# A change to a kernel

A Trainium2 kernel in raw Bass. Each change is traced through the code before it is run; then its result is given, and at the end why.

## The inputs

From the reference program:

~~~python
D_MODEL = 1024
BATCH = 1
SEQ = 256
DEPTH = 2
GRID_W = 64
CTX_LEN = 256
BLOCK = 128
EPS = 1e-6
ROPE_THETA = 10000.0
A_HEADS = 8
A_KV_HEADS = 2
A_HEAD_DIM = 128
A_Q = A_HEADS * A_HEAD_DIM
A_KV = A_KV_HEADS * A_HEAD_DIM
B_WIDTH = 512
B_CONV = 31
EVEN_IN = A_Q + 2 * A_KV + 2 * B_WIDTH
EVEN_OUT = A_Q + B_WIDTH
C_HEADS = 16
C_KV_HEADS = 2
C_HEAD_DIM = 64
C_WINDOW = 128
C_Q = C_HEADS * C_HEAD_DIM
C_KV = C_KV_HEADS * C_HEAD_DIM
D_INNER = 1024
D_HEAD_DIM = 64
D_HEADS = D_INNER // D_HEAD_DIM
D_STATE = 128
D_GROUPS = 2
D_CONV = 5
D_CHUNK = 128
D_XBC = D_INNER + 2 * D_GROUPS * D_STATE
ODD_CTX_LO = C_Q
ODD_CTX_HI = C_Q + 2 * C_KV + D_XBC + 2 * D_HEADS
ODD_IN = ODD_CTX_HI + D_INNER
ODD_OUT = C_Q + D_INNER
FFN_HIDDEN = -(-8 * D_MODEL // (3 * 256)) * 256
kernel_name = 'hybrid_prefix_diffusion_trunk'
~~~

The reference program's inputs, by name, type and shape:

~~~text
x: float32 [1, 256, 1024]
c: float32 [1, 1024]
ctx: float32 [1, 256, 1024]
c_ctx: float32 [1024]
mod_w: float32 [2, 1024, 6144]
mod_b: float32 [2, 6144]
norm1_g: float32 [2, 1024]
norm2_g: float32 [2, 1024]
ffn_w_in: float32 [2, 1024, 5632]
ffn_w_out: float32 [2, 2816, 1024]
ev_w_in: float32 [1, 1024, 2560]
ev_w_out: float32 [1, 1536, 1024]
ev_q_g: float32 [1, 128]
ev_k_g: float32 [1, 128]
ev_dw_w: float32 [1, 31, 512]
ev_dw_b: float32 [1, 512]
ev_cn_g: float32 [1, 512]
ev_cn_b: float32 [1, 512]
od_w_in: float32 [1, 1024, 3872]
od_w_out: float32 [1, 2048, 1024]
od_q_g: float32 [1, 64]
od_k_g: float32 [1, 64]
od_sink: float32 [1, 16]
od_conv_w: float32 [1, 5, 1536]
od_conv_b: float32 [1, 1536]
od_dt_bias: float32 [1, 2, 16]
od_A_log: float32 [1, 2, 16]
od_D: float32 [1, 16]
od_gnorm_g: float32 [1, 1024]
~~~

## The kernel

This version passes the check below. Parts that the changes do not touch are left out, as marked.

~~~python
import math
from contextlib import ExitStack
import numpy as np
import concourse.bass as bass
from concourse import mybir
F32 = mybir.dt.float32
F32R = mybir.dt.float32r
BF16 = mybir.dt.bfloat16
ALU = mybir.AluOpType
ACT = mybir.ActivationFunctionType
AX = mybir.AxisListType
P = 128
D = 1024
KD = D // P
LAT = 256
CTX = 256
T = LAT + CTX
TT = T // P
LT = LAT // P
DEPTH = 2
EPS = 1e-6
GRID_W = 64
# ... lines 23 to 25 left out
BT = B_WIDTH // P
C_HEADS, C_HD, C_WINDOW = 16, 64, 128
S_HEADS, S_HD, S_STATE, S_GROUPS, S_CONV = 16, 64, 128, 2, 5
# ... lines 29 to 33 left out
RAW_SLOTS = 4
MOD_COLS = 2048
NEG = -1e30
CONST_COLS = {}
# ... lines 38 to 42 left out
        CONST_COLS[name] = (at, n)
        at += n
    return at
CONST_N = _const_layout()
def _rope(head_dim):
    rows = LAT // GRID_W
    row = np.repeat(np.arange(rows), GRID_W).astype(np.float32)
    col = np.tile(np.arange(GRID_W), rows).astype(np.float32)
# ... lines 51 to 93 left out
DWW = 240
# ... lines 95 to 98 left out
        self.eng, self.sem, self.n = eng, sem, 0
# ... lines 100 to 109 left out
def build_trunk(nc, a, out):
    with ExitStack() as ctx:
# ... lines 112 to 124 left out
        def view(name, shape, offset, dtype=F32):
            return nc.alloc_sbuf_tensor_at(name, [P] + list(shape), dtype, offset=offset)
        r_x, r_h, r_big = region(KD * T * 4), region(2 * KD * T * 4), region(2 * 12 * T * 4)
        r_raw, r_split = region(RAW_SLOTS * 8192), region(4 * 8192)
        r_const, r_misc = region(CONST_N * 4), region(29632)
        X = view("X", [KD, T], r_x)
# ... lines 131 to 139 left out
        const = view("const", [CONST_N], r_const)
# ... lines 141 to 149 left out
        identB = view("identB", [P], region(256), BF16)
        maskB = view("maskB", [2, P], region(512), BF16)
# ... lines 152 to 187 left out
        dts = view("dts", [8, TT * 32], r_misc + 24576)
        dt_, da = dts[:, 6, :], dts[:, 7, :]
        XB = view("XB", [XBC_T, 2, LAT + S_CONV - 1], r_big)
        r_xc = r_big + 24960
        XC = view("XC", [10, T], r_xc)
        Cc = view("Cc", [S_GROUPS, LAT], r_xc + 10 * T * 4)
        HF = view("HF", [2, KD, T], r_h)
        XS = [HF[:, t // 2, 4 * (t % 2):4 * (t % 2) + 4, LAT:T] for t in range(TT)]
        XDT = [[HF[:, c, 4 * d:4 * d + 4, 0:LAT] for d in range(2)] for c in range(LT)]
        state = view("state", [4, 2, 512], r_big)
        Btok = view("Btok", [TT, S_GROUPS * S_STATE], r_big + 12288)
        XW = view("XW", [2, S_INNER], r_big + 16384)
        Cd = view("Cd", [4, 512], r_big + 16384)
        Dcol = view("Dcol", [KD], region(32))
# ... lines 202 to 215 stand in the diff
        f_gate = view("f_gate", [2, T], r_misc)
        f_h = view("f_h", [2, T], r_misc + 4096)
        otile = view("otile", [LT, D], r_h)
        def cst(name, lo=0, hi=None, p0=0, p1=P):
            s, n = CONST_COLS[name]
            return const[p0:p1, s + lo:s + (n if hi is None else hi)]
        acc = psum("acc", [P, 4, 512])
        pmod = psum("pmod", [P, 512])
        p5 = psum("p5", [P, 512])
        p67 = psum("p67", [P, 2, 512])
        p6, p7 = p67[:, 0, :], p67[:, 1, :]
        sbank = [acc[:, 0, :], acc[:, 1, :], p7[:, :]]
        po = [p5, p6]
        stbank = [acc[:, 0, :], acc[:, 1, :], acc[:, 2, :], acc[:, 3, :], p5[:, :], p6[:, :], pmod[:, :], p7[:, :]]
        S = {}
        def s(name):
            if name not in S:
                S[name] = sem(name)
            return S[name]
        raw_loaded = [s(f"raw_loaded{i}") for i in range(RAW_SLOTS)]
        hi_split, lo_split, block_done = s("hi_split"), s("lo_split"), s("block_done")
# ... lines 237 to 254 left out
        for n, (_, src, col) in enumerate(blocksA):
# ... lines 256 to 264 left out
        NW = lambda: sum(i[0] == "w" for i in stream)
# ... lines 266 to 277 left out
        stream += [("w", src, 0, KD, col, 32 if kind == "dt" else BC) for kind, src, col in blocksC]
        C_OUT = NW()
# ... lines 280 to 282 left out
            stream += [("mod", 1, j, k) for k in range(KD)]
        stream += od_out_blocks[1:]
# ... lines 285 to 291 stand in the diff
        w_index = {r: n for n, r in enumerate(w_raw)}
        m_index = {r: n for n, r in enumerate(m_raw)}
# ... lines 294 to 308 left out
        def small_rows(eng, part):
            for slot, r0, n, src in VECTORS[part::2]:
                eng.dma_start(vrow[r0:r0 + n, slot, :], src).then_inc(s("small_loaded"), 16)
# ... lines 312 to 316 left out
        def _(sp):
            for t in range(0, TT, LT):
                src = (a["x"] if t < LT else a["ctx"])[0]
                sp.dma_start(xin[:, t:t + LT, :], src.rearrange("(t p) d -> p t d", p=P)).then_inc(s("x_loaded"), 16)
# ... lines 321 to 329 left out
            def load(r):
                item = stream[r]
                free(r)
                if item[0] == "mod":
                    _, l, j, k = item
# ... lines 335 to 337 left out
                else:
                    _, src, k0, kt, col, cols = item
# ... lines 340 to 363 left out
            for r in range(FF[0][0]):
                if r == KD + 2:
                    first = sum(CONST_COLS["spread"])
                    sp.dma_start(const[:, first:], a["const"][:, first:]).then_inc(s("tables_loaded"), 16)
# ... lines 368 to 379 left out
            for half in range(2):
                for c in range(LT):
                    sp.wait_ge(*((s("out_first"), c + 1) if half == 0 else (s(f"out_ready{c}"), 1)))
                    cols = slice(512 * half, 512 * half + 512)
                    sp.dma_start(out[0, c * P:(c + 1) * P, cols], otile[:, c, cols]).then_inc(s("out_stored"), 16)
            sp.wait_ge(s("out_stored"), 16 * 2 * LT)
        def splitters(eng, kind):
            def split(w, it=None):
# ... lines 388 to 390 left out
                if kind == "hi":
                    eng.wait_ge(raw_loaded[r % RAW_SLOTS], at(16 * (r // RAW_SLOTS + 1), it, 16))
                    if w >= 2:
                        eng.wait_ge(block_done, at(w - 1, it, 4))
                    nc.scalar.activation(w_hi[:, w % 2, 0:n], raw[:, r % RAW_SLOTS, 0:n], ACT.Copy).then_inc(hi_split, 1)
                else:
                    eng.wait_ge(hi_split, at(w + 1, it, 4))
                    nc.vector.tensor_tensor(w_lo[:, w % 2, 0:n], raw[:, r % RAW_SLOTS, 0:n],
                                            w_hi[:, w % 2, 0:n].bitcast(F32), ALU.subtract).then_inc(lo_split, 1)
            return split
        def conv_C(i):
            if i < 10:
                return (XC[:, i, :].rearrange("p (s t) -> p s t", s=2), lambda tap: XB[:, i, :, tap:tap + LAT])
            return Cc[:, i - 10, :], lambda tap: XB[:, i, 0, tap:tap + LAT]
        XS_BANK = (p5, pmod, p5, pmod, p7, p5, pmod, p7)
# ... lines 406 to 417 stand in the diff
            return vec[:, CVW + XBC_T * tap + i:CVW + XBC_T * tap + i + 1]
        reads = {"act": 0, "dve": 0}
        A_READS, C_READS = [], []
        for kind, _, _ in blocksA:
# ... lines 422 to 437 left out
        for kind, _, _ in blocksC:
# ... lines 439 to 445 left out
        def _(pool):
            step = Chain(pool, s("pool_step"))
            nc.gpsimd.memset(U[:, :, :, :], 0.0).then_inc(s("pads_A"), 1)
            def norm_lo(n, t):
                for f in range(KD):
# ... lines 451 to 455 left out
                    nc.gpsimd.tensor_tensor(Hlo[:, f, 0:t], n_h[:, f % 4, 0:t], Hhi[:, f, 0:t].bitcast(F32),
                                            ALU.subtract).then_inc(s("h_lo"), 1)
# ... lines 458 to 464 left out
            for i in range(8, XBC_T):
# ... lines 466 to 469 left out
                for tap in range(1, S_CONV):
                    step(nc.gpsimd.tensor_scalar(z, src(tap), cvw(tap, i), 0.0, ALU.mult, ALU.add))
                    ins = nc.gpsimd.tensor_tensor(o, o, z, ALU.add)
                    if tap < S_CONV - 1:
# ... lines 474 to 494 stand in the diff
            step = Chain(act, s("act_step"))
            split = splitters(act, "hi")
            A = nc.scalar.activation
            first = sum(CONST_COLS["spread"])
            act.dma_start(const[:, 0:first], a["const"][:, 0:first]).then_inc(s("const_loaded"), 16)
# ... lines 500 to 504 left out
            def square(n, f, t, updates=0):
# ... lines 506 to 509 left out
                A(n_sq[:, f % 2, 0:t], X[:, f, 0:t], ACT.Square).then_inc(s("sq_ready"), 1)
            for f in range(1, KD, 2):
                act.wait_ge(s("xT_done"), f + 1)
                A(X[:, f, :], acc[:, f % 4, :], ACT.Copy).then_inc(s("xT_act"), 1)
# ... lines 514 to 522 left out
            def norm(n, t, block):
                root(n, t)
                split(block)
                for f in range(KD):
                    act.wait_ge(s("h_ready"), KD * n + f + 1)
                    A(Hhi[:, f, 0:t], n_h[:, f % 4, 0:t], ACT.Copy).then_inc(s("h_hi"), 1)
            root(0, T)
            split(0)
            for f in range(KD):
                act.wait_ge(s("h_ready"), f + 1)
                A(Hhi[:, f, :], n_h[:, f % 4, :], ACT.Copy).then_inc(s("h_hi"), 1)
            nk = 0
            for n, (kind, _, _) in enumerate(blocksA):
                split(n + 1)
                lo = 2 * (n % 2)
                if kind in ("g", "k", "q"):
                    act.wait_ge(block_done, n + 1)
                if kind == "g":
                    A(sgate[:, n:n + 2, :], acc[:, lo:lo + 2, :], ACT.Sigmoid).then_inc(read_act, 1)
# ... lines 542 to 551 left out
                if nk == 2 and kind == "q":
                    act.wait_ge(s("aux_done"), 1)
                    for h in range(A_KV):
                        A(krt[:, h, :], (p5, p7)[h][:, :], ACT.Sqrt, scale=1.0 / A_HD, bias=epsc[:, 0:1])\
                            .then_inc(s("krt_ready"), 1)
# ... lines 557 to 559 left out
            def attention(layer, units, O_hi, tile_units, pr, prT, nk_of, qcol, at_end, sink=None, between=None):
                n0 = layer * 32
                def out_hi(tile):
                    act.wait_ge(s("pv_done"), n0 + tile_units * (tile + 1))
                    w = tile_units * P if layer == 0 else LAT
                    A(O_hi[:, tile, 0:w], po[tile % 2][:, 0:w], ACT.Copy).then_inc(s("o_hi"), 1)
                def exp(u):
# ... lines 567 to 573 left out
                    if sink is not None:
                        A(sm[:, u % 3, 3:4], sink(u), ACT.Exp, bias=sm[:, u % 3, 1:2]).then_inc(s("sink_done"), 1)
# ... lines 576 to 624 left out
            def ffn(l, t):
                w = FF[l][1]
                for half, nt in enumerate(HALF):
# ... lines 628 to 632 left out
                    def up(w, q, it, pair, per, hcol):
                        split(w + q + 2, it)
                        act.wait_ge(read_dve, at(FFN_READS[l][2 * half]["dve"] + pair + 1, it, per))
                        A(hcol, f_h[:, :, 0:t], ACT.Copy).then_inc(s("hid_hi_done"), 1)
# ... lines 637 to 666 left out
            def xs_copy(k):
                act.wait_ge(s("xsT_done"), k + 1)
                A(xs_half(k), XS_BANK[k][:, :].rearrange("p (b n) -> p b n", b=2), ACT.Copy).then_inc(s("xs_act"), 1)
            for n, (kind, _, _) in enumerate(blocksC):
# ... lines 671 to 673 left out
                if n == 4:
# ... lines 675 to 678 left out
                    A(dts[:, 2, 0:32], ALOG, ACT.Exp).then_inc(s("spexp_ready"), 1)
# ... lines 680 to 690 left out
                act.wait_ge(block_done, w + n + 1)
                if kind == "x":
# ... lines 693 to 703 left out
                    else:
                        A(XB[:, 10:12, 0, 2:2 + LAT], acc[:, lo:lo + 2, 0:LAT], ACT.Copy).then_inc(read_act, 1)
                elif kind == "dt":
                    A(dtT[0:32, :], acc[0:32, lo, :], ACT.Copy).then_inc(read_act, 1)
                elif kind == "kv":
                    step(A(sqK, acc[:, lo, :].rearrange("p (s t) -> p s t", s=2), ACT.Square))
                    step(A(Kc[:, :], acc[:, lo, :], ACT.Copy, scale=vec[:, CKG:CKG + 1]))
                    A(vT[:, :], acc[:, lo + 1, :], ACT.Copy).then_inc(read_act, 1)
                elif kind == "q":
                    if nq >= 2:
                        act.wait_ge(s("aux_done"), 5 + nq)
                    step(A(sqQ[nq % 2], acc[:, lo:lo + 2, 0:LAT], ACT.Square))
                    A(Q[:, 2 * nq:2 * nq + 2, :], acc[:, lo:lo + 2, 0:LAT], ACT.Copy, scale=vec[:, CQG:CQG + 1])\
                        .then_inc(read_act, 1)
                    if nq == 0:
                        act.wait_ge(s("aux_done"), 6)
                        A(kroot, p5[:, :].rearrange("p (s t) -> p s t", s=2), ACT.Sqrt, scale=1.0 / C_HD, bias=epsc[:, 0:1])\
                            .then_inc(s("krt_ready"), 1)
                        act.wait_ge(s("vT_done"), 1)
# ... lines 723 to 730 stand in the diff
                    f = 2 * (n - 12)
                    A(Z[:, f:f + 2, :], acc[:, lo:lo + 2, 0:LAT], ACT.Silu).then_inc(read_act, 1)
            for k in range(4):
                act.wait_ge(s("xw_used"), (2, 2, 5, 5)[k])
                A(state[:, k // 2 * 2, k % 2, :], stbank[k // 2 * 4 + k % 2], ACT.Copy).then_inc(s("state_act"), 1)
            act.wait_ge(s("xw_used"), 6)
            def square_y(b):
                for f in (2 * b, 2 * b + 1):
                    act.wait_ge(s("yg_ready"), f + 1)
# ... lines 740 to 751 stand in the diff
            act.wait_ge(s("qsc_copied"), 1)
            A(qsc[:, 0:LT, :], qsc[:, 0:LT, :], ACT.Sqrt, scale=1.0 / C_HD, bias=epsc[:, 0:1]).then_inc(s("qsc_root"), 1)
            act.wait_ge(s("ssy_mm"), KD)
            A(yrs[:, :], pmod[:, 0:LAT], ACT.Sqrt, scale=1.0 / S_INNER, bias=epsc[:, 0:1]).then_inc(s("yrt_ready"), 1)
            def gated_hi(p):
                if 1 <= p <= 4:
                    for f in (2 * p - 2, 2 * p - 1):
                        act.wait_ge(s("yn_C"), f + 1)
                        A(mixC_hi[:, 8 + f, :], yN[:, f, :], ACT.Copy).then_inc(s("mixC_hi_done"), 1)
            def exp_pair(p):
# ... lines 762 to 770 left out
                A(smC[:, p % 3, 3, :], smC[:, p % 3, 7, :], ACT.Exp).then_inc(s("sinkC_done"), 1)
            def out_hi_C(tile):
                act.wait_ge(s("pvC_done"), 2 * tile + 2)
                A(mixC_hi[:, tile, :], p5[:, 0:LAT], ACT.Copy).then_inc(s("o_hi"), 1)
            exp_pair(0)
            for p in range(PAIRS):
# ... lines 777 to 781 left out
                A(probTC[:, p % 2, :, :], p67[:, :, :], ACT.Copy).then_inc(s("pTC_copied"), 1)
# ... lines 783 to 790 left out
            act.wait_ge(s("oT_done1"), 4 * LT)
            A(otile[:, 1, 512:1024], OUT_BANK[1][1][:, :], ACT.Copy).then_inc(s("out_ready1"), 1)
        @block.vector
        def _(dve):
# ... lines 795 to 801 left out
            for f in range(0, KD, 2):
                dve.wait_ge(s("xT_done"), f + 1)
                V_.tensor_copy(X[:, f, :], acc[:, f % 4, :]).then_inc(s("xT_dve"), 1)
            GROUPS = [(l, j) for l in range(DEPTH) for j in range(3)]
            def mod_copy(n):
                dve.wait_ge(mod_used, KD * (n + 1))
                V_.tensor_copy(modc[:, :], pmod[:, :]).then_inc(s("modc_ready"), 1)
# ... lines 809 to 875 left out
            def conv_taps(n):
                for _ in range(min(n, len(taps))):
# ... lines 878 to 882 left out
                    else:
                        dve.wait_ge(s("conv_dve"), tile_count[i])
                        col = vec[:, DWW + tap * BT + i:DWW + tap * BT + i + 1]
# ... lines 886 to 935 left out
            def attention(layer, O_hi, O_lo, pr, nk_of, qcol, at_end, sink=None, between=None):
# ... lines 937 to 967 left out
                def out_lo(tile):
                    dve.wait_ge(s("o_hi"), 8 * layer + tile + 1)
                    w = T if layer == 0 else LAT
                    V_.tensor_tensor(O_lo[:, tile, 0:w], po[tile % 2][:, 0:w], O_hi[:, tile, 0:w].bitcast(F32),
                                     ALU.subtract).then_inc(s("o_lo"), 1)
# ... lines 973 to 994 left out
            def conv_norm():
# ... lines 996 to 1000 left out
                for n, i in enumerate(CONV_ORDER):
                    dve.wait_ge(s("mixA_hi"), n + 1)
                    V_.tensor_tensor(hid_lo[:, 8 + i, :], yz[:, i % 2, :], hid_hi[:, 8 + i, :].bitcast(F32),
                                     ALU.subtract).then_inc(s("mixA_lo"), 1)
            attention(0, hid_hi, hid_lo, prob, lambda u: (0, 4) if u % 4 < 2 else (2, 2),
                      lambda u: qsc[:, u % 4, u // 4:u // 4 + 1], conv_norm, between=conv_centre)
            def update(l, g0, pair, m, t, it=None):
                for i in range(2):
                    for v in range(t // LAT):
# ... lines 1010 to 1012 left out
                        else:
                            xs = X[:, bass.ds(it * 4 + (m + i), 1), cols].rearrange("p a t -> p (a t)")
                            gt = mod[:, l, bass.ds(it * 4 + (g0 + m + i), 1), v:v + 1].rearrange("p a v -> p (a v)")
                        ins = V_.scalar_tensor_tensor(out=xs, in0=acc[:, 2 * pair + i, cols], scalar=gt, in1=xs,
                                                      op0=ALU.mult, op1=ALU.add)
                ins.then_inc(read_dve, 1)
            def out_projection(w, l, t, first=0):
                for n, (pair, _) in enumerate(OUT_ORDER[l]):
                    if n >= first:
                        split(w + n + 1)
                    if n in (2, 3, 5, 7):
                        dve.wait_ge(block_done, w + n + 1)
                        update(l, G1, pair % 2, 2 * pair, t)
# ... lines 1026 to 1031 stand in the diff
                w = FF[l][1]
                hid = sum(HALF) // 2 * l
                for half, nt in enumerate(HALF):
                    R = FFN_READS[l][2 * half]
                    def up(w, q, it, pair, per, hi, lo):
                        split(w + q + 1, it)
                        dve.wait_ge(block_done, at(w + q + 1, it, 4))
                        dve.wait_ge(read_act, at(R["act"] + pair + 1, it, per))
                        V_.tensor_tensor(f_h[:, :, 0:t], acc[:, 2:4, 0:t], f_gate[:, :, 0:t], ALU.mult)\
# ... lines 1041 to 1043 left out
                        V_.tensor_tensor(lo, f_h[:, :, 0:t], hi.bitcast(F32), ALU.subtract).then_inc(s("hid_lo_done"), 1)
# ... lines 1045 to 1056 left out
                    if half == 0:
                        with dve.Fori(0, 2) as it:
                            for q in range(4):
                                split(w + q + 2, it)
                                if q % 2:
                                    dve.wait_ge(block_done, at(w + q + 1, it, 4))
                                    update(l, G2, q // 2, 2 * (q // 2), t, it)
                    else:
                        for q in range(8):
                            if q and (l == 0 or q < 7):
                                split(w + q + 1)
                            if q % 2:
                                dve.wait_ge(block_done, w + q + 1)
                                update(l, G2, (q // 2) % 2, 2 * (q // 2), t)
                            if l == 1 and q == 6:
                                dve.wait_ge(s("oT_done0"), 4 * LT)
# ... lines 1073 to 1077 left out
            def softplus():
# ... lines 1079 to 1091 left out
                V_.scalar_tensor_tensor(out=by_tile(da), in0=by_tile(dt_), scalar=-1.0,
                                        in1=dts[:, 2, 0:32].unsqueeze(1).to_broadcast([P, TT, 32]), op0=ALU.mult,
                                        op1=ALU.mult).then_inc(s("da_ready"), 1)
# ... lines 1095 to 1101 stand in the diff
            def btok_copy(k):
                dve.wait_ge(s("bT_done"), k + 1)
                t = XS_TILES[2 * k]
                V_.tensor_copy(Btok[:, t:t + 2, :], (p6, p5)[k][:, :].rearrange("p (t n) -> p t n", t=2))\
                    .then_inc(s("btok_ready"), 1)
            def xw(n):
                t = SRC[n][0]
# ... lines 1109 to 1115 left out
                V_.tensor_tensor(XW[:, n % 2, :].rearrange("p (b h n) -> p b h n", b=4, h=4), by_head(XS[t]),
                                 head_cols(DW[:, n, :]), ALU.mult).then_inc(s("xw_ready"), 1)
            norm(2, T)
            w = C_IN
            for n, (kind, _, _) in enumerate(blocksC):
                split(w + n + 1)
                if n == 13:
                    dve.wait_ge(s("aux_done"), 10)
                    V_.tensor_copy(qrowC, p7[0:16, 0:LAT]).then_inc(s("qrow_ready"), 1)
# ... lines 1125 to 1143 left out
                if n == 3:
                    dve.wait_ge(s("dtT_done"), 1)
                    dve.wait_ge(s("rows_loaded"), 64)
                    V_.tensor_tensor(dts[:, 0, :].rearrange("p (t h) -> p t h", t=TT),
                                     p7[:, 0:TT * 32].rearrange("p (t h) -> p t h", t=TT),
                                     DTB.unsqueeze(1).to_broadcast([P, TT, 32]), ALU.add).then_inc(s("dt_ready"), 1)
                if n == 6:
                    softplus()
                if n == 8:
                    dve.wait_ge(s("aux_done"), 6)
                    rope(Kc[:, 0:LAT], p6[:, 0:LAT], modc[:, 0:LAT], cst("cosC"), cst("sinC"))
                    dve.wait_ge(s("krt_ready"), 3)
# ... lines 1156 to 1163 left out
                if n in (1, 3, 4, 5):
# ... lines 1165 to 1167 left out
                    for tap in range(S_CONV):
                        for i in (2 * j, 2 * j + 1):
# ... lines 1170 to 1174 left out
                                ins = V_.scalar_tensor_tensor(out=o, in0=src(tap), scalar=cvw(tap, i), in1=o,
                                                              op0=ALU.mult, op1=ALU.add)
                            if tap == S_CONV - 1:
# ... lines 1178 to 1183 stand in the diff
                    rope(Q[:, 2 * nq:2 * nq + 2, :], p6[:, :].rearrange("p (s t) -> p s t", s=2), ropeC, both(cst("cosC")),
                         both(cst("sinC")))
# ... lines 1186 to 1195 stand in the diff
            def join(k, used):
                dve.wait_ge(s("state_act"), 2 * k)
                dve.wait_ge(s("xw_used"), used)
# ... lines 1199 to 1205 stand in the diff
                ins.then_inc(s("state_dve"), 1)
            xw(2)
            xdt(0, 0)
            xw(3)
            xdt(1, 0)
            xw(4)
            join(1, 3)
            xw(5)
# ... lines 1214 to 1229 stand in the diff
                for i in range(2):
                    f = 2 * b + i
                    y = XC[:, f, 0:LAT]
# ... lines 1233 to 1252 stand in the diff
            dve.wait_ge(s("qsc_root"), 2)
            step(V_.reciprocal(qsc[:, 0:LT, :], qsc[:, 0:LT, :]))
            step(V_.tensor_scalar(qsc[:, 0:LT, :], qsc[:, 0:LT, :], C_HD ** -0.5, None, ALU.mult))
            def gated_norm(p):
# ... lines 1257 to 1264 left out
                if 2 <= p < 6:
                    for f in (2 * p - 4, 2 * p - 3):
                        dve.wait_ge(s("mixC_hi_done"), f + 1)
                        V_.tensor_tensor(mixC_lo[:, 8 + f, :], yN[:, f, :], mixC_hi[:, 8 + f, :].bitcast(F32),
                                         ALU.subtract).then_inc(s("mixC_lo_done"), 1)
            def softmax_pairs(v, u):
                if v is not None:
                    tile, t, sv = v // 2, v % 2, smC[:, v % 3, :, :]
# ... lines 1273 to 1286 left out
                if v is not None:
# ... lines 1288 to 1290 left out
                    V_.tensor_scalar(sv[:, 1, :], sv[:, 5, :], -1.0, None, ALU.mult).then_inc(s("nbC_ready"), 1)
# ... lines 1292 to 1319 left out
            dve.wait_ge(s("oT_done1"), 4 * LT)
            V_.tensor_copy(otile[:, 0, 512:1024], OUT_BANK[1][0][:, :]).then_inc(s("out_ready0"), 1)
        @block.tensor
        def _(pe):
            mm = nc.tensor.matmul
            ident = cst("ident")
            def T_(o, x, n=P):
                return nc.tensor.transpose(o, x, cst("ident", 0, n, 0, n))
# ... lines 1328 to 1542 left out
            def out_turn(half):
                for b in range(4):
# ... lines 1545 to 1547 left out
                    for c in range(LT):
                        T_(OUT_BANK[half][c][:, b * P:(b + 1) * P], X[:, f, c * P:(c + 1) * P])\
                            .then_inc(s(f"oT_done{half}"), 1)
            def ffn(l, t):
                w = FF[l][1]
                hid = sum(HALF) // 2 * l
                for half, nt in enumerate(HALF):
# ... lines 1555 to 1557 left out
                    def up_or_gate(w, q, it, pair, per):
# ... lines 1559 to 1562 left out
                        product([acc[:, 2 * side + m, 0:t] for m in range(2)], w_h, w_l, H(t), KD,
                                ready=stream_in(2 * l + 1) if half == 0 and q == 0 else None).then_inc(block_done, 1)
# ... lines 1565 to 1575 left out
                    def ffn_out(w, q, it, per, pair_use):
# ... lines 1577 to 1584 left out
                        product([acc[:, q // 2 % 2 * 2 + m, 0:t] for m in range(2)], w_h, w_l,
                                lambda j: (hid_hi[:, kt * (q % 2) + j, 0:t], hid_lo[:, kt * (q % 2) + j, 0:t]),
                                kt, first=(q % 2 == 0), last=(q % 2 == 1)).then_inc(block_done, 1)
# ... lines 1588 to 1600 left out
            def auxC(m):
                if m == 0:
                    pe.wait_ge(read_act, C_READS[7][1])
                    mm(p5[:, :], cst("pair"), sqK, start=True, stop=True)
                    mm(p6[:, 0:LAT], cst("rotC"), Kc[:, 0:LAT], start=True, stop=True).then_inc(s("aux_done"), 1)
# ... lines 1606 to 1612 left out
                for i in range(2):
                    ins = mm(p6[:, i * LAT:(i + 1) * LAT], cst("rotC"), Q[:, 2 * (m - 1) + i, :], start=True, stop=True)
# ... lines 1615 to 1622 left out
            def b_turn(k):
                pe.wait_ge(s("xc_ready"), XBC_T)
                for b in range(4):
# ... lines 1626 to 1631 stand in the diff
                lo = 2 * (n % 2)
                if n >= 2:
                    who, count = C_READS[n - 2]
# ... lines 1635 to 1637 left out
                if kind == "dt":
                    for k in range(KD):
                        xh, xl = H(T)(k)
                        for p_, (wt, xt) in enumerate(((w_h, xh), (w_h, xl), (w_l, xh))):
                            ins = mm(acc[0:32, lo, :], wt[:, k, :], xt, start=(k == 0 and p_ == 0),
# ... lines 1643 to 1647 left out
                ins.then_inc(block_done, 1)
# ... lines 1649 to 1657 left out
                if n == 8:
                    for t in range(TT):
                        ins = T_(pmod[:, t * P:(t + 1) * P], vT[:, t * P:(t + 1) * P])
                    ins.then_inc(s("vT_done"), 1)
                if n == 9:
                    pe.wait_ge(s("da_ready"), 1)
                    pe.wait_ge(s("v_ready"), 1)
                    da_of = lambda t, d: dts[:, 7, 32 * t + 16 * d:32 * t + 16 * d + 16]
                    for k, parts in enumerate(CUM):
# ... lines 1667 to 1675 stand in the diff
                if n == 13:
                    pe.wait_ge(s("qrow_ready"), 2)
                    pe.wait_ge(s("rope_done"), 10)
                    for t in range(LT):
                        ins = T_(p6[:, 16 * t:16 * t + 16], qrowC[:, t * P:(t + 1) * P], 16)
# ... lines 1681 to 1693 left out
                    pe.wait_ge(s("qsc_copied"), 1)
                    b_turn(0)
            pe.wait_ge(s("xs_act"), 3)
# ... lines 1697 to 1703 stand in the diff
            pe.wait_ge(read_act, after_C_in["act"])
            pe.wait_ge(read_dve, after_C_in["dve"])
            pe.wait_ge(s("btok_ready"), 2)
            for n, (t, k, first, last) in enumerate(((2, 0, 1, 0), (3, 0, 0, 1), (0, 1, 1, 1), (2, 2, 1, 0), (3, 2, 0, 1),
# ... lines 1708 to 1757 stand in the diff
            pe.wait_ge(s("k2_ready"), 1)
            pe.wait_ge(s("yg_ready"), KD)
            pe.wait_ge(s("cexp_ready"), 16)
            pe.wait_ge(s("maskB_ready"), 2)
            def scores_pair(p):
# ... lines 1763 to 1765 left out
                for e in range(2):
                    rows_ = slice(64 * e, 64 * e + 64)
                    mm(acc[:, 2 * (p % 2) + e, :], Q[rows_, tile, t * P:(t + 1) * P], K2[rows_, tile // 4, :],
                       start=True, stop=False, skip_group_check=True)
# ... lines 1770 to 1805 left out
            out_block(1, 0)
            pv_pair(PAIRS - 1)
            for n in range(1, 8):
# ... lines 1809 to 1822 stand in the diff
TAPS = ((0, 0), (0, 0), (4, 5), (5, 7), (4, 5), (5, 8), (5, 5), (4, 1), (4, 1), (3, 1))
CONV_STATS = 22
# ... lines 1825 to 1829 left out
PAIRS = C_HEADS * LT // 2
MOD_STEPS_C = {8 * g + p: [8 * g + k for k in ks] for g in range(2)
               for p, ks in enumerate(((0,), (1, 2), (3,), (4, 5), (6,), (7,)))}
# ... lines 1833 to 1849 left out
~~~

## The check

Each version is built for the chip and then run in the instruction-level simulator with its race detector on. The run must end, and the outputs must be finite and agree with the reference within bounds. A version can fail by a data race, a semaphore race, a deadlock, NaN or inf, wrong values, a read of memory that it has not written, or a refusal by the build. The simulator fills memory that was never written with NaN and refuses most reads of bytes that still belong to an earlier tile. The race detector takes semaphore waits and drains, with what follows from them, as order. Queue order serves between TensorE's matmuls and transposes, except in the row-tile case below; on another engine it does not order a compute instruction's write after an earlier compute instruction's read, whatever the distance. It also counts as data races, when nothing orders them, two engines on one PSUM bank and 32-partition quadrant, reads included; two matmuls from different row tiles of one tiling mode into one bank and quadrant; and two Pool instructions in which different Q7 cores both read or both write the same 16 partitions, the cores being counted from each operand's start partition. A wait on an engine's compute instruction covers its earlier compute instructions. Most reads of SBUF or PSUM bytes last written under another tensor's name are refused, padding included.

## Change 1, to the kernel above

~~~diff
--- before.py
+++ after.py
@@ -202,14 +202,16 @@
         ysq = view("ysq", [2, LAT], r_misc + 24576 + 512)
         yN = view("yN", [KD, LAT], r_h + 20480)
         yrs = view("yrs", [LAT], r_h + 28672)
-        EX = view("EX", [12, 16], r_xc + 22528)
-        PL = view("PL", [4, 16], r_xc + 22528 + 768)
-        DW = view("DW", [6, 16], r_xc + 22528 + 1024)
-        CB = X[:, :, LAT:LAT + P]
+        EX = view("EX", [8, 16], r_xc + 22528)
+        DW = view("DW", [6, 16], r_xc + 22528 + 512)
+        sel = view("sel", [2, 32], r_misc + 28672, F32R)
+        acsR = view("acsR", [KD, T], r_x, F32R)
+        acs = acsR[0:64, 4:8, LAT + P:T]
+        CB = X[:, 0:2, LAT:T]
         sqQ = [X[:, 2 * i:2 * i + 2, LAT:T] for i in range(2)]
         sqK = X[:, 4:6, LAT:T]
         kroot = X[:, 6:8, LAT:T]
-        qrowC = X[0:16, 4, LAT:T]
+        qrowC = X[0:16, 0, LAT:T]
         ropeC = modc[:, :].rearrange("p (s t) -> p s t", s=2)
         probC = view("probC", [3, 2, T], r_h)
         probTC = view("probTC", [2, 2, T], r_h + 12288)
@@ -285,7 +287,6 @@
         add_ffn(1)
         A_OUT = len(blocksA)
         idle = (C_OUT + 1) % 2 * 8192
-        rx = view("rx", [4, 512], r_split + idle)
         seg = view("seg", [4, 512], r_split + 16384 + idle)
         w_raw = [r for r, i in enumerate(stream) if i[0] == "w"]
         m_raw = [r for r, i in enumerate(stream) if i[0] == "mod"]
@@ -406,12 +407,12 @@
         ROT_BANK = (p6, p5)
         OUT_BANK = ((p5, p6), (p7, pmod))
         RB = (p5, p6, p7)
+        by_head2 = lambda x: x.rearrange("p (e t) -> p e t", e=2)
         def xs_half(k):
             return XS[XS_TILES[k // 2]][:, 2 * (k % 2):2 * (k % 2) + 2, :]
         def decayed_C(eng, k):
-            b, c, _ = SEG[k]
-            cv = Cd[:, k % 4, :].rearrange("p (h i) -> p h i", h=4)
-            return eng.tensor_tensor(cv, cv, Cc[:, b // 2, c * P:(c + 1) * P].unsqueeze(1).to_broadcast([P, 4, P]), ALU.mult)
+            cv = by_head2(Cd[:, k % 4, :])
+            return eng.tensor_tensor(cv, cv, Cc[:, k // 8, :].unsqueeze(1).to_broadcast([P, 2, LAT]), ALU.mult)
         def x_block(j):
             return j + (j > 0)
         def cvw(tap, i):
@@ -474,21 +475,9 @@
                         step(ins)
                 ins.then_inc(s("conv_C_pool"), 1)
                 pool.wait_ge(s("conv_C_pool"), i - 7)
-            pool.wait_ge(block_done, C_OUT)
-            pool.wait_ge(s("da_ready"), 1)
-            for k, (b, c, d) in enumerate(SEG):
-                if k >= 4:
-                    pool.wait_ge(s("R_mm"), k - 3)
-                at_ = 32 * c + 16 * d + 4 * b
-                nc.gpsimd.tensor_tensor(rx[:, k % 4, :].rearrange("p (h i) -> p h i", h=4),
-                                        cst(("upto", "from")[d]).unsqueeze(1).to_broadcast([P, 4, P]),
-                                        dts[:, 7, at_:at_ + 4].unsqueeze(2).to_broadcast([P, 4, P]), ALU.mult)\
-                    .then_inc(s("rx_ready"), 1)
-                if k >= 4 and k % 2:
-                    pool.wait_ge(s("cexp_ready"), k - 3)
-                    decayed_C(nc.gpsimd, k - 4).then_inc(s("cd_pool"), 1)
-            pool.wait_ge(s("cexp_ready"), 14)
-            decayed_C(nc.gpsimd, 13).then_inc(s("cd_pool"), 1)
+            for k in range(1, 16, 2):
+                pool.wait_ge(s("cexp_ready"), k + 1)
+                decayed_C(nc.gpsimd, k).then_inc(s("cd_pool"), 1)
             norm_lo(3, LAT)
         @block.scalar
         def _(act):
@@ -723,8 +712,8 @@
                         A(Vc[:, :, :], pmod[:, :].rearrange("p (t n) -> p t n", t=TT), ACT.Copy).then_inc(s("v_ready"), 1)
                     if nq == 2:
                         act.wait_ge(s("cum_mm"), 1)
-                        step(A(PL[:, :, :], pmod[:, 64:128].rearrange("p (n h) -> p n h", n=4), ACT.Copy))
-                        A(EX[:, :, :], pmod[:, 0:192].rearrange("p (n h) -> p n h", n=12), ACT.Exp)\
+                        A(acs, p5[0:64, :].rearrange("p (n i) -> p n i", n=4), ACT.Copy).then_inc(s("acs_hi"), 1)
+                        A(EX[:, :, :], pmod[:, 0:128].rearrange("p (n h) -> p n h", n=8), ACT.Exp)\
                             .then_inc(s("ex_ready"), 1)
                     nq += 1
                 elif kind == "z":
@@ -740,12 +729,19 @@
                     if f >= 2:
                         act.wait_ge(s("ssy_mm"), f - 1)
                     A(ysq[:, f % 2, :], XC[:, f, 0:LAT], ACT.Square).then_inc(s("ysq_ready"), 1)
-            for k in range(16):
-                act.wait_ge(s("seg_ready"), k + 1)
-                A(seg[:, k % 4, :], seg[:, k % 4, :], ACT.Exp).then_inc(s("decay_ready"), 1)
+            def start_decay(k):
+                act.wait_ge(s("R_mm"), k + 1)
                 if k >= 4:
                     act.wait_ge(s("inter_mm"), k - 3)
                 A(Cd[:, k % 4, :], RB[k % 3][:, :], ACT.Exp).then_inc(s("cexp_ready"), 1)
+            start_decay(0)
+            for k in range(16):
+                if k + 1 < 16:
+                    start_decay(k + 1)
+                act.wait_ge(s("seg_mm"), k + 1)
+                if k >= 4:
+                    act.wait_ge(s("intra_mm"), k - 3)
+                A(seg[:, k % 4, :], RB[k % 3][:, :], ACT.Exp).then_inc(s("decay_ready"), 1)
                 if k % 4 == 1 and k > 4:
                     square_y(k // 4 - 1)
             square_y(3)
@@ -1026,6 +1022,13 @@
             out_projection(A_OUT, 0, T, 1)
             norm(1, T)
             split(FF[0][1] + 1)
+            for q in range(2):
+                rows_ = slice(32 * q, 32 * q + 32)
+                for n, sign in enumerate((1.0, -1.0)):
+                    V_.tensor_scalar(sel[rows_, n, :], cst("ident", 32 * q, 32 * q + 32, 32 * q, 32 * q + 32), sign, None,
+                                     ALU.mult).then_inc(s("sel_ready"), 1)
+            V_.tensor_copy(identB[:, :], cst("ident")).then_inc(s("maskB_ready"), 1)
+            V_.tensor_copy(maskB[:, :, :], cst("mask").rearrange("p (t n) -> p t n", t=2)).then_inc(s("maskB_ready"), 1)
             V_.tensor_copy(identB[:, :], cst("ident")).then_inc(s("maskB_ready"), 1)
             V_.tensor_copy(maskB[:, :, :], cst("mask").rearrange("p (t n) -> p t n", t=2)).then_inc(s("maskB_ready"), 1)
             def ffn(l, t):
@@ -1095,7 +1098,7 @@
             dt_of = lambda t, d: dts[:, 6, 32 * t + 16 * d:32 * t + 16 * d + 16]
             by_head = lambda x: x.rearrange("p b (h n) -> p b h n", n=S_HD)
             head_cols = lambda x: x.rearrange("p (b h) -> p b h", b=4).unsqueeze(3).to_broadcast([P, 4, 4, S_HD])
-            SRC = ((2, 0, 0), (3, 0, 1), (0, 0, 10), (2, 1, 2), (3, 1, 3), (1, 1, 11))
+            SRC = ((2, 0, 0), (3, 0, 1), (0, 0, 6), (2, 1, 2), (3, 1, 3), (1, 1, 7))
             def xs_copy(k):
                 dve.wait_ge(s("xsT_done"), k + 1)
                 V_.tensor_copy(xs_half(k), XS_BANK[k][:, :].rearrange("p (b n) -> p b n", b=2)).then_inc(s("xs_dve"), 1)
@@ -1178,6 +1181,10 @@
                                 ins.then_inc(s("conv_C_dve"), 1)
                             else:
                                 step(ins)
+                if n == 11:
+                    dve.wait_ge(s("acs_hi"), 1)
+                    V_.tensor_tensor(acs[32:64, :, :], p5[32:64, :].rearrange("p (n i) -> p n i", n=4),
+                                     acs[32:64, :, :].bitcast(F32), ALU.subtract).then_inc(s("acs_ready"), 1)
                 if 9 <= n <= 12:
                     nq = n - 9
                     dve.wait_ge(s("aux_done"), 7 + nq)
@@ -1186,10 +1193,7 @@
             dve.wait_ge(s("bT_done"), 2)
             btok_copy(1)
             dve.wait_ge(s("cb_mm"), 1)
-            pcb = pmod[:, :].rearrange("p (n i) -> p n i", n=4)
-            for d, tri in ((0, "upto"), (1, "from")):
-                V_.tensor_tensor(CB[:, 4 * d:4 * d + 4, :], pcb, cst(tri).unsqueeze(1).to_broadcast([P, 4, P]),
-                                 ALU.mult).then_inc(s("cb_ready"), 1)
+            V_.tensor_copy(CB, pmod[:, :].rearrange("p (g t) -> p g t", g=2)).then_inc(s("cb_ready"), 1)
             def xdt(c, d):
                 V_.tensor_tensor(by_head(XDT[c][d]), by_head(XS[c]), head_cols(dt_of(c, d)), ALU.mult)\
                     .then_inc(s("xdt_ready"), 1)
@@ -1199,7 +1203,7 @@
                 to, frm = state[:, 2 * k - 1, :, :], state[:, 2 * k - 2, :, :]
                 step(V_.tensor_tensor(to.rearrange("p g (h n) -> p (g h) n", n=S_HD),
                                       frm.rearrange("p g (h n) -> p (g h) n", n=S_HD),
-                                      EX[:, 7 + k, :].unsqueeze(2).to_broadcast([P, S_HEADS, S_HD]), ALU.mult))
+                                      EX[:, 3 + k, :].unsqueeze(2).to_broadcast([P, S_HEADS, S_HD]), ALU.mult))
                 for g in range(2):
                     ins = V_.tensor_tensor(state[:, 2 * k - 1, g, :], state[:, 2 * k - 1, g, :],
                                            stbank[4 * k - 2 + g], ALU.add)
@@ -1214,16 +1218,6 @@
             xdt(1, 1)
             xdt(0, 1)
             join(2, 6)
-            def segments(k):
-                b, c, d = SEG[k]
-                dve.wait_ge(s("R_mm"), k + 1)
-                if k >= 4:
-                    dve.wait_ge(s("intra_mm"), k - 3)
-                for h in range(4):
-                    col = PL[:, 2 * d + c, 4 * b + h:4 * b + h + 1]
-                    ins = V_.tensor_scalar(seg[:, k % 4, h * P:(h + 1) * P], RB[k % 3][:, h * P:(h + 1) * P], col, 0.0,
-                                           ALU.subtract, ALU.min)
-                ins.then_inc(s("seg_ready"), 1)
             def gate_y(b):
                 dve.wait_ge(s("intra_mm"), 4 * b + 4)
                 dve.wait_ge(s("inter_mm"), 4 * b + 4)
@@ -1233,20 +1227,15 @@
                     step(V_.scalar_tensor_tensor(out=y, in0=y, scalar=Dcol[:, f:f + 1],
                                                  in1=acc[:, b, i * LAT:(i + 1) * LAT], op0=ALU.mult, op1=ALU.add))
                     V_.tensor_tensor(y, y, Z[:, f, :], ALU.mult).then_inc(s("yg_ready"), 1)
-            segments(0)
-            segments(1)
             for k in range(16):
-                b, c, d = SEG[k]
-                heads4 = lambda x: x.rearrange("p (h i) -> p h i", h=4)
+                q, d = k // 2, k % 2
                 dve.wait_ge(s("decay_ready"), k + 1)
-                sv = heads4(seg[:, k % 4, :])
-                V_.tensor_tensor(sv, sv, CB[:, 4 * d + 2 * c + b // 2, :].unsqueeze(1).to_broadcast([P, 4, P]), ALU.mult)\
-                    .then_inc(s("m_ready"), 1)
-                if k % 2 == 0 or k == 15:
+                sv = by_head2(seg[:, k % 4, :])
+                cb = CB[:, q // 4, :].unsqueeze(1).to_broadcast([P, 2, LAT])
+                V_.tensor_tensor(sv, sv, cb, ALU.mult).then_inc(s("m_ready"), 1)
+                if k % 2 == 0:
                     dve.wait_ge(s("cexp_ready"), k + 1)
                     decayed_C(V_, k).then_inc(s("cd_dve"), 1)
-                if k + 2 < 16:
-                    segments(k + 2)
                 if k % 4 == 0 and k:
                     gate_y(k // 4 - 1)
             gate_y(3)
@@ -1626,6 +1615,8 @@
                     t, g = XS_TILES[2 * k] + b // 2, b % 2
                     ins = T_((p6, p5)[k][:, b * P:(b + 1) * P], XC[:, 8 + g, t * P:(t + 1) * P])
                 ins.then_inc(s("bT_done"), 1)
+            up_at, _ = CONST_COLS["upto"]
+            both_ways = const[:, up_at:up_at + 2 * P]
             w = C_IN
             pe.wait_ge(read_dve, FFN_READS[0][3]["dve"] + 4)
             for n, (kind, _, _) in enumerate(blocksC):
@@ -1667,9 +1658,14 @@
                         for i, (tri, t, d) in enumerate(parts):
                             ins = mm(pmod[:, 16 * k:16 * k + 16], cst(tri), da_of(t, d), start=(i == 0),
                                      stop=(i == len(parts) - 1))
+                    pe.wait_ge(s("krt_ready"), 3)
+                    for t in range(LT):
+                        for half in range(2):
+                            ins = mm(p5[32 * half:32 * half + 32, t * LAT:(t + 1) * LAT], dts[:, 7, 32 * t:32 * t + 32],
+                                     both_ways, start=True, stop=True)
                     ins.then_inc(s("cum_mm"), 1)
                 if n == 12:
-                    pe.wait_ge(s("krt_ready"), 3)
+                    pe.wait_ge(s("acs_ready"), 1)
                     pe.wait_ge(s("ex_ready"), 1)
                     xs_turn(0)
                     xs_turn(1)
@@ -1697,7 +1693,7 @@
             b_turn(1)
             pe.wait_ge(s("xs_dve"), 4)
             for n in range(4):
-                c, g = n // 2, n % 2
+                g, c = n // 2, n % 2
                 ins = mm(pmod[:, n * P:(n + 1) * P], XC[:, 8 + g, c * P:(c + 1) * P], Cc[:, g, c * P:(c + 1) * P],
                          start=True, stop=True)
             ins.then_inc(s("cb_mm"), 1)
@@ -1708,50 +1704,74 @@
                                                      (1, 3, 1, 1))):
                 pe.wait_ge(s("xw_ready"), n + 1)
                 if n == 5:
-                    pe.wait_ge(s("cb_ready"), 2)
+                    pe.wait_ge(s("cb_ready"), 1)
                     pe.wait_ge(s("xs_act"), 4)
                 for g in range(2):
                     ins = mm(stbank[2 * k + g], Btok[:, t, g * P:(g + 1) * P], XW[:, n % 2, g * 512:(g + 1) * 512],
                              start=bool(first), stop=bool(last))
                 ins.then_inc(s("xw_used"), 1)
             def decays(k):
+                q, d = k // 2, k % 2
                 if k >= 3:
-                    pe.wait_ge(s("cexp_ready"), k - 2)
-                pe.wait_ge(s("rx_ready"), k + 1)
-                mm(RB[k % 3][:, :], cst("ones"), rx[:, k % 4, :], start=True, stop=True).then_inc(s("R_mm"), 1)
+                    pe.wait_ge(s("decay_ready"), k - 2)
+                for e in range(2):
+                    r = 16 * d + 2 * q + e
+                    ins = mm(RB[k % 3][:, e * LAT:(e + 1) * LAT].rearrange("p (c i) -> p c i", c=LT), sel[0:64, 0, r:r + 1].to_broadcast([64, P]), acs[:, d:4:2, :],
+                             start=(e == 0), stop=False, skip_group_check=True)
+                ins.then_inc(s("R_mm"), 1)
+            def segments(k):
+                q, d = k // 2, k % 2
+                pe.wait_ge(s("cexp_ready"), k + 1)
+                r = 16 * d + 2 * q
+                rb = RB[k % 3][:, :].rearrange("p (h c i) -> p h c i", h=2, c=LT)
+                for c in range(LT):
+                    ins = mm(rb[:, :, c, :], acs[:, 2 * c + d, :],
+                             sel[0:64, 1, r:r + 2].unsqueeze(2).to_broadcast([64, 2, P]), start=False, stop=False,
+                             skip_group_check=True)
+                ins = mm(RB[k % 3][:, :].rearrange("p (n i) -> p n i", n=4), identB[:, :],
+                         maskB[:, 1 - d, :].unsqueeze(1).to_broadcast([P, 4, P]), start=False, stop=True,
+                         skip_group_check=True)
+                ins.then_inc(s("seg_mm"), 1)
             def sum_y(b):
                 for f in (2 * b, 2 * b + 1):
                     pe.wait_ge(s("ysq_ready"), f + 1)
                     mm(pmod[:, 0:LAT], cst("ones"), ysq[:, f % 2, :], start=(f == 0), stop=(f == KD - 1))\
                         .then_inc(s("ssy_mm"), 1)
+            pe.wait_ge(s("sel_ready"), 4)
+            pe.wait_ge(s("maskB_ready"), 2)
             pe.wait_ge(s("state_act"), 4)
             decays(0)
             decays(1)
-            pe.wait_ge(s("state_dve"), 2)
-            decays(2)
+            segments(0)
             for k in range(16):
-                b, c, d = SEG[k]
-                if k < 4:
-                    pe.wait_ge(s("xdt_ready"), k + 1)
-                st = SEG_STATE[(c, d)]
-                outs = [acc[64 * (h % 2):64 * (h % 2) + 64, b, h // 2 * LAT + c * P:h // 2 * LAT + (c + 1) * P]
-                        for h in range(4)]
+                q, d = k // 2, k % 2
+                if k + 1 < 16:
+                    segments(k + 1)
+                if k and k + 2 < 16:
+                    decays(k + 2)
+                if k < 2:
+                    pe.wait_ge(s("xdt_ready"), 2 * k + 2)
+                outs = [(c, e, acc[64 * e:64 * e + 64, q // 2, q % 2 * LAT + c * P:q % 2 * LAT + (c + 1) * P])
+                        for c in range(LT) for e in range(2)]
                 pe.wait_ge(s("m_ready"), k + 1)
-                for h in range(4):
-                    ins = mm(outs[h], XDT[c][d][:, b, h * S_HD:(h + 1) * S_HD], seg[:, k % 4, h * P:(h + 1) * P],
-                             start=(k % 4 == 0 and h < 2), stop=False, skip_group_check=True)
+                if k == 0:
+                    pe.wait_ge(s("state_dve"), 1)
+                for c, e, o in outs:
+                    at_ = (2 * (q % 2) + e) * S_HD
+                    ins = mm(o, XDT[c][d][:, q // 2, at_:at_ + S_HD], seg[:, k % 4, (2 * e + c) * P:(2 * e + c + 1) * P],
+                             start=(k % 4 == 0 and c == 0), stop=False, skip_group_check=True)
                 ins.then_inc(s("intra_mm"), 1)
-                if k % 2 and k < 15:
-                    pe.wait_ge(s("cd_pool"), k // 2 + 1)
-                else:
-                    pe.wait_ge(s("cd_dve"), (k + 1) // 2 + 1)
-                for h in range(4):
-                    hh = 4 * (b % 2) + h
-                    ins = mm(outs[h], state[:, st, b // 2, hh * S_HD:(hh + 1) * S_HD], Cd[:, k % 4, h * P:(h + 1) * P],
-                             start=False, stop=(k % 4 == 3), skip_group_check=True)
+                if k == 0:
+                    pe.wait_ge(s("state_dve"), 2)
+                pe.wait_ge(s("cd_pool") if k % 2 else s("cd_dve"), k // 2 + 1)
+                for c, e, o in outs:
+                    at_ = (2 * (q % 4) + e) * S_HD
+                    ins = mm(o, state[:, SEG_STATE[(c, d)], q // 4, at_:at_ + S_HD],
+                             Cd[:, k % 4, (2 * e + c) * P:(2 * e + c + 1) * P], start=False, stop=(k % 4 == 3),
+                             skip_group_check=True)
                 ins.then_inc(s("inter_mm"), 1)
-                if k + 3 < 16:
-                    decays(k + 3)
+                if k == 0:
+                    decays(2)
                 if k % 4 == 2 and k > 4:
                     sum_y(k // 4 - 1)
             sum_y(3)
@@ -1809,14 +1829,11 @@
                 out_block(1, n)
             ffn(1, LAT)
             out_turn(1)
-SEG = [(b, c, d) for b in range(4) for c, d in ((0, 0), (1, 0), (1, 1), (0, 1))]
 SEG_STATE = {(0, 0): 0, (1, 0): 1, (1, 1): 2, (0, 1): 3}
 XS_TILES = (2, 3, 0, 1)
 CUM = [
     (("after", 2, 0), ("ones", 3, 0)), (("after", 3, 0),),
     (("before", 2, 1),), (("before", 3, 1), ("ones", 2, 1)),
-    (("upto", 0, 0),), (("upto", 1, 0),),
-    (("from", 0, 1),), (("from", 1, 1),),
     (("ones", 0, 0),), (("ones", 1, 1),),
     (("after", 0, 0),), (("before", 1, 1),),
 ]
~~~

### Trace

1. Hunks in order.
- Views: `EX` becomes 8 rows and `DW` moves. `PL` and `rx` go. `sel` and `acs` (under the name `acsR`, over X) are new. `CB` and `qrowC` move inside X.
- `decayed_C` works on two heads by LAT.
- Pool: the `rx` loop goes, and the odd `decayed_C` calls are now eight, k = 15 having moved here from DVE.
- ACT: `acs` copy with `acs_hi`, shorter `EX`, `start_decay`, and Exp from PSUM into `seg`.
- DVE: `sel` writes, a second `identB`/`maskB` pair, the low half of `acs`, one `CB` copy, `segments` removed.
- PE: prefix matmuls into p5, new `decays`/`segments`, `SEG` removed, `CUM` cut to 8 entries.

2. `CUM` indices. The kept entries are 0..3, then ones at 4 and 5, then after/before at 6 and 7. `join(k)` reads `EX[:, 3 + k, :]`, giving 4 and 5 for k = 1, 2. `SRC` uses 6 and 7. ACT reads `pmod[:, 0:128]`, which is 8*16 columns. `EX` takes 512 bytes and `DW` starts at +512 and takes 384. The numbers agree.

3. Contents of `acs`. The matmul for t writes `p5[32*half:..., t*LAT:(t+1)*LAT]` from 32 columns of da, giving row r = 16*d+h and column block n = 2*t+direction. The moving operand is `const[:, up_at:up_at + 2*P]`, which needs "from" to lie right after "upto". The layout lines are left out, so that is not settled here. Each `start=True` clears bits in its own quadrant of p5, and no partial sum is open, so nothing is lost.

4. Is p5 free at that time? Its earlier content is the kroot statistic, read by ACT before `krt_ready` 3, and PE now waits `krt_ready` 3 at n == 9. ACT then reads p5 after `cum_mm` 1. DVE reads `p5[32:64]` after `acs_hi` 1. PE reuses p5 at n == 12 after `acs_ready` 1. ACT and DVE never share the bank unordered. DVE has one PSUM input and one SBUF input, legal. Rows 0..31 hold the rounded high part and rows 32..63 hold value minus high part.

5. Does `acs` overwrite live X bytes? It covers X[0:64, 4:8, 384:512], over `sqK` and `kroot`. PE reads `sqK` before `cum_mm`. DVE uses kroot in its n == 8 part. ACT writes `acs` in the third q block, n = 10, behind `block_done` w+11. That block needs the DVE split of index w+10, issued in trip 9, after the n == 8 part. Later X updates in layer 1 use t = LAT, so columns 0..255. `acs` survives, and it is always read under the `acsR` name.

6. `qrowC` now lies over `sqQ[0]`. Its write waits `aux_done` 10, past the PE read for nq = 2 (9). `CB` is written after `cb_mm`, and the PE transposes of `qrowC` come earlier in PE order. `pmod` is laid out g*256+c*128, matching `g, c = n // 2, n % 2`. `cb_ready` is incremented once and waited at 1.

7. `decays(k)`. For k = 3: q = 1, d = 1, r = 18+e. `sel[0:64, 0, r:r+1]` picks rows r and r+32; moving `acs[:, 1:4:2, :]` gives c = 0, 1. Output columns are e*256 + c*128 + i. The e = 0 start clears the bank's bits and e = 1 overwrites. `segments` adds -acs over j for each c and both heads, then the mask. The diagonal becomes zero. K = 64 starts at row 0, so no second row tile reaches the bank.

8. Mask direction. In attention, keys one tile back are allowed at column >= partition, keys one tile ahead at column <= partition. If slot 1 is the former, `maskB[:, 1 - d, :]` serves d = 0 (target i >= source j), provided the diagonal is open. With a window of 128 inclusive it is. The table contents are left out, so this stays a moderate doubt.

9. Ring of RB banks and semaphores, first trips. PE: decays 0, 1 (`R_mm` 2), `segments(0)` needs `cexp_ready` 1, given by `start_decay(0)`. Trip 0: `segments(1)` needs cexp 2, which ACT's trip 0 gives before it needs `seg_mm`. `m_ready` 1 follows `decay_ready` 1. `decays(2)` ends the trip, p7 free after `state_dve` 2. Trip 1: `segments(2)` needs cexp 3, from `R_mm` 3. `decays(3)` needs `decay_ready` 1. Trip 6: `segments(7)` needs cexp 8, behind `R_mm` 8 (issued in trip 5) and `inter_mm` 4. `decays(8)` needs decay 6. Last: k = 15 issues neither. No cycle appears.

10. Reuse. `Cd` slot k%4 waits `inter_mm` k-3 and `seg` slot waits `intra_mm` k-3, each the reader of k-4. Bank (k+2)%3 was last read by Exp k-1, and `decay_ready` >= k covers it. `square_y(0)` in ACT trip 5 needs `yg_ready`, from DVE trip 4, needing `inter_mm` 4. `sum_y(0)` comes in PE trip 6. Pool gives `cd_pool` k//2+1 for odd k, 8 in all; DVE gives 8 for even k. `Cd` lies over `XW`, but `R_mm` 1 follows every PE read of `XW`.

11. Heads. q = 5, e = 1 is head 11: XDT block 2, offset 3*64; state group 1, offset 3*64; output `acc[64:128, 2, 256..]`, feature 5. The `start` with c == 0 at k%4 == 0 covers both halves of the partitions; the later columns find clear bits. `xdt_ready` 2 then 4 matches the DVE order (0,0), (1,0), (1,1), (0,1).

12. Space for `sel`: r_misc+28672 to +28928, past `dts` (ends 28672), inside 29632. Another view there is possible in the omitted lines; not decidable. Its rows 32..63 come from ident rows and columns 32..63, and `sel_ready` reaches 4.

13. The doubled pair. DVE writes `identB`, `maskB`, `identB`, `maskB`, so `maskB_ready` reaches 4 while PE waits 2. Can PE read before the second pair? It has by then waited `btok_ready` 2 and `state_act` 4, and the former is a later DVE instruction, so both pairs are covered. Write after write on one engine remains with no wait between. The check's text denies queue order only to a write after a read. The Trainium skill's Vector page measures same-engine staleness for adjacent read-after-write and finds one intervening op removes it; it does not say how a rewrite two instructions later is judged. Values are identical. This is the main exposure to a race verdict.

14. Weighing. No certain fault was met. The ring, indices and bank ownership close. The riskiest new access is ACT's `acs` write over kroot, closed by `block_done` w+11 through the lo split. Residual doubts are the doubled DVE writes, the constant layout and the mask diagonal. The forecast is a pass, with a data race as the nearest alternative.

Verdict before the run: it passes the check (chance of passing: 62 in 100).

### Result

The version failed with a data race.

~~~text
RaceCondition: Single-core race (core 0)
WRITE(identB_69) without proper synchronization with prior op WRITE(identB_69) which is DVE instruction #424, but this WRITE is only synchronized with DVE instructions through #414.
Prior Instruction I-3036 : DVE TensorCopy out=[dt.bfloat16@identB_69_set:[[128, 128], [1, 128]]] in=[dt.float32@const_59_set:[[3008, 128], [1, 128]]]  update:S[maskB_ready]++1
Current Instruction I-3038 : DVE TensorCopy out=[dt.bfloat16@identB_69_set:[[128, 128], [1, 128]]] in=[dt.float32@const_59_set:[[3008, 128], [1, 128]]]  update:S[maskB_ready]++1
~~~

## Trying a fix

Step 13 already found it: I-3036 and I-3038 are the first and second `identB` copies. The later write needs order after DVE #424 but is synchronized only through #414. The change's added pair set it off; one copy of each tile must remain.

~~~diff
--- before.py
+++ after.py
@@ -1030,6 +1030,4 @@
             V_.tensor_copy(identB[:, :], cst("ident")).then_inc(s("maskB_ready"), 1)
             V_.tensor_copy(maskB[:, :, :], cst("mask").rearrange("p (t n) -> p t n", t=2)).then_inc(s("maskB_ready"), 1)
-            V_.tensor_copy(identB[:, :], cst("ident")).then_inc(s("maskB_ready"), 1)
-            V_.tensor_copy(maskB[:, :, :], cst("mask").rearrange("p (t n) -> p t n", t=2)).then_inc(s("maskB_ready"), 1)
             def ffn(l, t):
                 w = FF[l][1]
~~~

One write of `identB` and one of `maskB` remain, so neither rewrite exists. `maskB_ready` ends at 2, exactly what both printed PE waits ask, and `sel_ready` still reaches 4. No space or order changes elsewhere. The remaining risk is a second fault that the early stop hid: the bytes under `sel`, the table layout behind `both_ways`, or the mask direction. A pass is much likelier. Chance of passing: 88 in 100.

The patched version passed the check.

The run confirms that the duplicated writes were the fault and that no other one stood behind them in the simulator; the patched version was not run on a chip. The patch cures it: one write of each tile remains, `maskB_ready` ends at 2, and no order is added. It gives up nothing of the change, and no printed line shows the same slip elsewhere. The doubts over left-out lines, such as the bytes under `sel`, produced no failure.

## Why change 1 failed

The rule comes from the check's text and the message together: semaphore waits and drains make order, queue order is granted between TensorE's matmuls and transposes except for two matmuls from different row tiles of one tiling mode into one bank and quadrant, and two writes of the same bytes on VectorE need order from a wait or a drain. No wait or drain stands between the two copies of either tile. Before the change, each tile was written once at this place, so there was no pair to order.

On a chip the fault is likely harmless. The skill's tensor-engine page calls the Vector queue strict FIFO, and both copies carry the same bytes from unchanged `const`. PE reads `identB` in `segments` only after `btok_ready` 2, a later DVE increment. Only the checker objects; not run on a chip.

The trace in hindsight. Step 13 reached the exact lines and the exact kind of fault, but left them as the main exposure to a race verdict instead of a certain fault. It argued that the check's text "denies queue order only to a write after a read". That took silence as permission: the same text lists what counts as order, semaphore waits and drains, and grants queue order to TensorE.

The step also set the skill's read-after-write measurement, where one intervening op removes the staleness, beside a write after a write, and noted that the values are identical. The detector compares no values. The pair could be read straight off the diff, with the duplicate lines as unchanged context below the added ones.

Step 14 then ranked this certain pair as a residual doubt beside the mask direction and the constant layout. The patched version left both of those as they were and passed, so neither was a fault under this check. The recounted numbers in steps 2, 5, 9 and 10 hold.

To carry over. When a hunk adds lines identical to the context just below them, treat the duplicated VectorE writes as two writes of the same bytes and look between them for a drain, or for a wait that covers the first write. Under this detector neither queue order, an instruction in between nor equal values replaces it.
